# A change to a kernel

A Trainium2 kernel in raw Bass. Each change is traced through the code before it is run; then its result is given, and at the end why.

## The inputs

From the reference program:

~~~python
D_MODEL = 1024
BATCH = 1
SEQ = 256
DEPTH = 1
N_META = 16
CONV_CH = D_MODEL
CONV_WIDTH = 31
RET_HEADS = 4
RET_DK = 256
RET_DV = 512
RET_CHUNK = 128
ROPE_BASE = 10000.0
COLS_CONV = 2 * CONV_CH
COLS_Q = RET_HEADS * RET_DK
COLS_K = RET_HEADS * RET_DK
COLS_V = RET_HEADS * RET_DV
COLS_G = RET_HEADS * RET_DV
COLS_GATE = 2 * D_MODEL
PROJ_COLS = COLS_CONV + COLS_Q + COLS_K + COLS_V + COLS_G + COLS_GATE
N_EXPERTS = 32
TOP_K = 4
D_EXPERT = D_MODEL
SWIGLU_LIMIT = 7.0
SWIGLU_ALPHA = 1.702
EXPERT_BLOCK = 128
EPS = 1e-5
kernel_name = "hybrid_conv_retention_moe_block"
_drawn_inputs = setup_inputs
def setup_inputs(seed: int = 0) -> dict:
    key = jax.random.key(seed)
    ks = jax.random.split(key, 24)
    f32 = jnp.float32
    nrm = lambda k, shape, scale: jax.random.normal(k, shape, f32) * scale
    gain = lambda k, shape: 1.0 + 0.02 * jax.random.normal(k, shape, f32)
    return {
        "x": jax.random.normal(ks[0], (BATCH, SEQ, D_MODEL), f32),
        "meta_tokens": nrm(ks[1], (N_META, D_MODEL), 1.0),
        "norm_mix_w": gain(ks[2], (DEPTH, D_MODEL)),
        "w_in": nrm(ks[3], (DEPTH, D_MODEL, PROJ_COLS), D_MODEL ** -0.5),
        "conv_dw_w": nrm(ks[4], (DEPTH, CONV_WIDTH, CONV_CH), CONV_WIDTH ** -0.5),
        "conv_dw_b": nrm(ks[5], (DEPTH, CONV_CH), 0.02),
        "conv_ln_w": gain(ks[6], (DEPTH, CONV_CH)),
        "conv_ln_b": nrm(ks[7], (DEPTH, CONV_CH), 0.02),
        "w_conv_out": nrm(ks[8], (DEPTH, CONV_CH, D_MODEL), CONV_CH ** -0.5),
        "b_conv_out": nrm(ks[9], (DEPTH, D_MODEL), 0.02),
        "ret_gn_w": gain(ks[10], (DEPTH, RET_HEADS * RET_DV)),
        "w_ret_out": nrm(ks[11], (DEPTH, RET_HEADS * RET_DV, D_MODEL), (RET_HEADS * RET_DV) ** -0.5),
        "w_mix_out": nrm(ks[12], (DEPTH, D_MODEL, D_MODEL), D_MODEL ** -0.5),
        "norm_ffn_w": gain(ks[13], (DEPTH, D_MODEL)),
        "w_router": nrm(ks[14], (DEPTH, D_MODEL, N_EXPERTS), D_MODEL ** -0.5),
        "b_router": nrm(ks[15], (DEPTH, N_EXPERTS), 0.01),
        "w_gate_up": nrm(ks[16], (DEPTH, N_EXPERTS, D_MODEL, 2 * D_EXPERT), D_MODEL ** -0.5),
        "b_gate_up": nrm(ks[17], (DEPTH, N_EXPERTS, 2 * D_EXPERT), 0.02),
        "w_down": nrm(ks[18], (DEPTH, N_EXPERTS, D_EXPERT, D_MODEL), D_EXPERT ** -0.5),
        "b_down": nrm(ks[19], (DEPTH, N_EXPERTS, D_MODEL), 0.02),
        "norm_final_w": gain(ks[20], (D_MODEL,)),
    }
def setup_inputs(seed=0):
    import zlib
    import numpy as np
    out = dict(_drawn_inputs(seed))
    spreads = {}
    factors = {'b_gate_up': 5.497, 'b_down': 6.367, 'norm_final_w': 2.958}
    for name, (base, spread) in spreads.items():
        noise = np.random.default_rng([zlib.crc32(name.encode()), seed]).standard_normal(out[name].shape)
        drawn = base * np.exp(spread * noise) if base else spread * noise
        out[name] = __import__('jax').numpy.asarray(drawn.astype(out[name].dtype))
    for name, factor in factors.items():
        out[name] = (out[name] * factor).astype(out[name].dtype)
    return out
~~~

## The kernel

This version passes the check below. Parts that the changes do not touch are left out, as marked.

~~~python
from contextlib import ExitStack
import concourse.bass as bass
from concourse import mybir
F32 = mybir.dt.float32
I32 = mybir.dt.int32
U32 = mybir.dt.uint32
R32 = mybir.dt.float32r
BF16 = mybir.dt.bfloat16
ALU = mybir.AluOpType
ACT = mybir.ActivationFunctionType
AX_X = mybir.AxisListType.X
P = 128
D = 1024
KC = D // P
META = 16
REAL = 256
TT = REAL // P
TALL = META + REAL
TAPS = 31
PADL = TAPS - 1 - META
HEADS = 4
DK = 256
# ... lines 23 to 34 stand in the diff
EPS = 1e-5
LIMIT = 7.0
# ... lines 37 to 41 left out
        self.eng, self.sem, self.base, self.n = eng, sem, 0, 0
# ... lines 43 to 45 left out
    def wait(self, back=0):
# ... lines 47 to 53 left out
def build_block(nc, a, out):
    with ExitStack() as ctx:
        def sb(name, shape, dt=F32):
            return ctx.enter_context(nc.sbuf_tensor(name, shape, dt))
        def sem(name):
            return ctx.enter_context(nc.semaphore(name))
        pb = ctx.enter_context(nc.psum_tensor("pb", [P, 8, 512], F32))
        ring = sb("ring", [P, 6, KC, UNIT])
# ... lines 62 to 65 left out
        ubuf = sb("ubuf", [P, KC * (PADL + TALL)])
        scratch = sb("scratch", [P, 11268])
        whi = sb("whi", [P, HS, HW], R32)
        wlo = sb("wlo", [P, HS, HW], R32)
        bias3 = sb("bias3", [P, 3 * D], BF16)
        pick_e = sb("pick_e", [P, SLOTS], BF16)
        eid = sb("eid", [P, SLOTS])
        par = sb("par", [P, NPAR])
        ident = sb("ident", [P, P])
        ones = sb("ones", [P, P])
        before = sb("before", [P, P])
        iota_s = sb("iota_s", [P, SLOTS])
# ... lines 78 to 81 left out
        stat = sb("stat", [P, 24])
        wt = sb("wt", [P, 32, 2])
        topi = sb("topi", [P, TT, 8], U32)
        onehot = sb("onehot", [P, TT, SLOTS], BF16)
        table = sb("table", [1, MAXB + 1], I32)
        nblocks = sb("nblocks", [1, 2], I32)
# ... lines 88 to 90 left out
        upad = ubuf[:, :].rearrange("p (a b) -> p a b", a=KC)
        yret = ubuf[:, 0:KC * REAL].rearrange("p (a b) -> p a b", a=KC)
        pair_at = [0]
        def pair_of(rows, n):
            views = [parts[0:rows, pair_at[0] + c * n:pair_at[0] + (c + 1) * n] for c in range(2)]
# ... lines 96 to 107 stand in the diff
            n = 1
            for s in shape:
                n *= s
            v = flat[:, at[0]:at[0] + n]
# ... lines 112 to 137 left out
        junk1 = dflat[:, 5 * D + 384:6 * D + 384]
        sq = flat[:, 0:KC * REAL].rearrange("p (a b) -> p a b", a=KC)
        sga = rT[:, 0:KC, :]
        sgb = rT[:, KC:2 * KC, :]
        rflat = rT[:, :, :].rearrange("p a b -> p (a b)")
# ... lines 143 to 154 stand in the diff
        lg, mask, gdense, slot = (tmp(TT, NE) for _ in range(4))
        top, topf, gate4 = tmp(TT, 8), tmp(TT, TOPK), tmp(TT, TOPK)
        assert at[0] <= 4096
        xres = flat[:, 4096:4096 + TT * D].rearrange("p (a b) -> p a b", a=TT)
        x3 = flat[:, 8192:8192 + PARTS * TT * D // 2].bitcast(BF16).rearrange("p (q a b) -> p q a b", q=PARTS, a=TT)
# ... lines 160 to 167 left out
        e_in = [sem(f"e_in{s}") for s in range(6)]
# ... lines 169 to 188 left out
            sem(n) for n in ("yr_done", "sga_done", "sgb_done", "gb_done", "vm_done", "merged"))
# ... lines 190 to 223 stand in the diff
        RET = ((4, 5), (2, 5), (0, 9), (4, 6))
        GATES = ((2, 6), (0, 10), (4, 7), (2, 7))
        CONV = ((0, 11), (4, 8))
        MIX = ((2, 8), (4, 9))
# ... lines 228 to 235 stand in the diff
            def load(s, src, u):
                cols_ = slice(u * UNIT, u * UNIT + UNIT) if isinstance(u, int) else bass.ds(u * UNIT, UNIT)
                sp.dma_start(ring[:, s, :, :], src[:, :, cols_]).then_inc(landed[s], 16)
            xr = a["x"][0].rearrange("(t p) n -> p t n", p=P)
            sp.dma_start(hm[0:META, :], a["meta_tokens"]).then_inc(meta_in, 16)
            sp.dma_start(hx[:, 0, :], xr[:, 0, :]).then_inc(x_in, 16)
            sp.dma_start(wmb, a["norm_mix_w"][0:1, :].to_broadcast([P, D])).then_inc(wmb_in, 16)
            sp.dma_start(hx[:, 1, :], xr[:, 1, :]).then_inc(x_in, 16)
# ... lines 244 to 256 left out
            sp.wait_ge(m_lop, 16)
            load(1, w_in, U_G + 1)
            with sp.Fori(0, HEADS - 1) as h:
                sp.wait_ge(m_lop, 6 * h + 18)
                load(2, w_in, h + (U_Q + 1))
                sp.wait_ge(m_lop, 6 * h + 20)
                load(3, w_in, h + (U_K + 1))
                sp.wait_ge(m_lov, 6 * h + 2)
                load(4, w_in, 2 * h + (U_V + 2))
                sp.wait_ge(m_lov, 6 * h + 4)
                load(5, w_in, 2 * h + (U_V + 3))
                sp.wait_ge(m_lov, 6 * h + 6)
# ... lines 269 to 281 stand in the diff
                    load(slots + c, srcs[c], units[c])
# ... lines 283 to 292 left out
            pair(CONV[1][0], (w_co, w_co), (2, 3), 46, 44)
# ... lines 294 to 334 stand in the diff
                sp.dma_start(outr[:, t, :], osb[:, t, :]).then_inc(out_in, 16)
            sp.wait_ge(out_in, 16 * TT)
        @block.gpsimd
        def _(pool):
            pool.memset(ident[:, :], 0.0).then_inc(consts, 1)
            pool.memset(ones[:, :], 1.0).then_inc(consts, 1)
            pool.memset(before[:, :], 1.0).then_inc(consts, 1)
# ... lines 342 to 360 left out
            for t in range(3):
                rows = META if t == 2 else P
# ... lines 363 to 386 left out
            def head(h, last):
# ... lines 388 to 407 left out
                rsqrt(stat[:, 18:20], stat[:, 16:18], 2).then_inc(gp_done, 1)
# ... lines 409 to 414 left out
            rsqrt(stat[:, 18:20], stat[:, 16:18], TT).then_inc(lnp_done, 1)
            for g in range(UC):
                m_low(GATES[g][0] + 1, 1, 2 * (M_GATES + 2 * g) + 3)
            for t in range(TT):
                pool.wait_ge(vr_done, 4 + t)
# ... lines 420 to 440 stand in the diff
        @block.tensor
        def _(pe):
            def copyT(o, i, n):
                return pe.transpose(o, i, ident[0:n, 0:n])
# ... lines 445 to 580 left out
            for t in range(TT):
# ... lines 582 to 584 left out
                                    start=(k == 0), stop=(k == KC - 1))
# ... lines 586 to 595 stand in the diff
                    for n in range(PARTS * TT):
# ... lines 597 to 640 stand in the diff
            gather()
            pe.wait_ge(h2_done, 4)
            for t in range(TT):
                for c in range(2):
                    pe.matmul(pb[:, 2 * t + c, :], ident[:, :], hx[:, t, c * 512:(c + 1) * 512],
# ... lines 646 to 704 stand in the diff
            rows = {0: a["conv_dw_w"][0].rearrange("w (c p) -> (w c) p", p=P)}
            sc.dma_start(prow[:, 0, :], rows[0][0:P, :]).then_inc(par_in, 16)
            sc.dma_start(prow[0:TAPS * KC - P, 1, :], rows[0][P:TAPS * KC, :]).then_inc(par_in, 16)
# ... lines 708 to 711 left out
            for t in range(3):
# ... lines 713 to 719 left out
                sc.activation(junk1[0:rows_, :], hm[0:META, :] if t == 2 else hx[:, t, :], ACT.Square,
                              accum_out=stat[0:rows_, t:t + 1]).then_inc(sq_done, 1)
# ... lines 722 to 838 left out
            for t in range(TT):
                sc.wait_ge(xn_done, 4 + t)
                sc.activation(x3[:, 0, t, :], xn2[:, t, :], ACT.Copy).then_inc(x3_rdy, 1)
            for t in range(TT):
                sc.wait_ge(x2t, t + 1)
                sc.activation(xn2T[:, :, t * P:(t + 1) * P],
                              pb[:, 4 + 2 * t:6 + 2 * t, :].rearrange("p b (k n) -> p (b k) n", n=P),
                              ACT.Copy).then_inc(x2e, 1)
            sc.wait_ge(xr_rdy, 1)
            sc.activation(x3[:, 1, :, :], xres[:, :, :], ACT.Copy).then_inc(x3_rdy, 1)
            for t in range(TT):
                sc.wait_ge(shift_done, t + 1)
# ... lines 851 to 907 stand in the diff
                    sc.wait_ge(sq_done, 5 + t)
                sc.activation(junk2, pb[:, 2 * t:2 * t + 2, :].rearrange("p a b -> p (a b)"), ACT.Square,
                              accum_out=stat[:, t:t + 1]).then_inc(sq_done, 1)
        @block.vector
        def _(dve):
            def variance(t, rows, n):
                dve.wait_ge(sq_done, n)
                dve.tensor_scalar(stat[0:rows, 3 + t:4 + t], stat[0:rows, t:t + 1], 1.0 / D, EPS, ALU.mult,
                                  ALU.add).then_inc(vr_done, 1)
            dve.memset(bias3[3 * NE:P, :], 0.0).then_inc(zeroed, 1)
# ... lines 918 to 922 left out
            for t in range(3):
                rows = META if t == 2 else P
# ... lines 925 to 928 left out
            for t in range(3):
                dve.wait_ge(colse, t + 1)
                if t < 2:
                    src = pb[:, 4 + 2 * t:6 + 2 * t, :].rearrange("p b (k n) -> p (b k) n", n=P)
                    tok = slice(META + t * P, META + (t + 1) * P)
                else:
                    src = pb[:, 1, 0:KC * META].rearrange("p (k n) -> p k n", n=META)
# ... lines 936 to 1124 left out
            half = MAXB // 2
# ... lines 1126 to 1132 left out
            dve.memset(table[0:1, 0:1], 0).then_inc(table_done, 1)
            dve.tensor_copy(table[0:1, 1:MAXB + 1], tabf[0:1, :]).then_inc(table_done, 1)
            dve.tensor_scalar(nblocks[:, 1:2], pend[0:1, NE - 1:NE], -1.0, None, ALU.add).then_inc(table_done, 1)
            dve.tensor_copy(nblocks[:, 0:1], pend[0:1, NE - 1:NE]).then_inc(table_done, 1)
# ... lines 1137 to 1151 stand in the diff
                do(dve.tensor_scalar(gate4[:, t, :], gate4[:, t, :], stat[:, 12 + t:13 + t], None, ALU.mult))
                do(dve.tensor_tensor(hot4[:, t], hot4[:, t], gate4[:, t, :].rearrange("p (k o) -> p k o", o=1)
# ... lines 1154 to 1232 stand in the diff
                dve.wait_ge(pow_done, 6 + t)
                dve.scalar_tensor_tensor(out=osb[:, t, :], in0=pb[:, 2 * t:2 * t + 2, :].rearrange("p a b -> p (a b)"),
                                         scalar=stat[:, 6 + t:7 + t], in1=nwb[:, 1, :], op0=ALU.mult,
                                         op1=ALU.mult).then_inc(out_rdy, 1)
NAMES = ["x", "meta_tokens", "norm_mix_w", "w_in", "conv_dw_w", "conv_dw_b", "conv_ln_w", "conv_ln_b", "w_conv_out",
         "b_conv_out", "ret_gn_w", "w_ret_out", "w_mix_out", "norm_ffn_w", "w_router", "b_router", "w_gate_up",
         "b_gate_up", "w_down", "b_down", "norm_final_w"]
def shape_tables():
# ... lines 1241 to 1243 left out
    ang = (inv[:, None] * np.arange(TALL, dtype=f)[None, :]).astype(f)
    lg = np.log1p(-np.exp2(-5.0 - np.arange(HEADS)))
    n = np.arange(TALL)[None, :] - np.arange(P)[:, None]
    dec = np.where(n[:, None, :] >= 0, np.exp(lg[None, :, None] * np.maximum(n, 0)[:, None, :]), 0.0) * DK ** -0.5
# ... lines 1248 to 1253 stand in the diff
    from concourse.bass_utils import run_bass_kernel_spmd as run
# ... lines 1255 to 1261 stand in the diff
    out = nc.dram_tensor("out_0", (1, REAL, D), F32, kind="ExternalOutput").ap()
    build_block(nc, aps, out)
    return run(nc, [arrays], core_ids=[0]).results[0]["out_0"]
~~~

## The check

Each version is built for the chip and then run in the instruction-level simulator with its race detector on. The run must end, and the outputs must be finite and agree with the reference within bounds. A version can fail by a data race, a semaphore race, a deadlock, NaN or inf, wrong values, a read of memory that it has not written, or a refusal by the build. The simulator fills memory that was never written with NaN and refuses most reads of bytes that still belong to an earlier tile.

## Change 1, to the kernel above

~~~diff
--- before.py
+++ after.py
@@ -23,12 +23,12 @@
 DV = 512
 VC = DV // P
 UNIT = 256
+HID = 512
 NE = 32
 TOPK = 4
 SLOTS = 64
 MAXB = 48
-STEPS = D // UNIT
-HALVES = 6
+LOADS = 12
 HW = KC * UNIT // 2
 HS = 4
 PARTS = 3
@@ -96,12 +96,11 @@
             pair_at[0] += 2 * n
             return views
         nhi, nlo = (v.rearrange("p (k n) -> p k n", k=KC) for v in pair_of(P, KC * TALL))
-        pair_at[0] = 0
-        xhi, xlo = (v.rearrange("p (k n) -> p k n", k=KC) for v in pair_of(P, KC * SLOTS))
-        ahi, alo = (v.rearrange("p (k n) -> p k n", k=2) for v in pair_of(P, 2 * SLOTS))
-        yhi, ylo = pair_of(SLOTS, D)
-        gslot = stat[0:SLOTS, 21:22]
-        hotT = pair_of(SLOTS, REAL)[0]
+        gslot = stat[:, 21:22]
+        xT = ubuf[:, 0:512].rearrange("p (k n) -> p k n", k=KC)
+        actT = ubuf[:, 512:1024].rearrange("p (s c n) -> p s c n", s=2, c=4)
+        ysb = ubuf[:, 1024:1536]
+        hotT = ubuf[:, 1536:1536 + REAL]
         flat = scratch[:, :]
         at = [0]
         def tmp(*shape):
@@ -143,12 +142,12 @@
         lnd = flat[:, KC * REAL:(KC + 1) * REAL].rearrange("p (t n) -> p t n", t=TT)
         brows = rflat[0:3 * NE, 0:3 * D]
         gatehot = flat[:, 0:TT * SLOTS].rearrange("p (a b) -> p a b", a=TT)
-        hg = flat[0:SLOTS, 256:256 + UNIT]
-        hu = flat[0:SLOTS, 512:512 + UNIT]
-        sig = flat[0:SLOTS, 768:768 + UNIT]
-        act = flat[0:SLOTS, 1024:1024 + UNIT]
-        gates = flat[0:SLOTS, 1280:1280 + REAL]
+        hg = flat[0:SLOTS, 256:256 + HID]
+        hu = flat[0:SLOTS, 768:768 + HID]
+        sig = flat[0:SLOTS, 1280:1280 + HID]
+        gates = flat[:, 1792:1792 + REAL]
         pick = flat[:, 2048:3072]
+        act = pick[0:SLOTS, :].rearrange("p (s n) -> p s n", s=2)
         at[0] = 3072
         wr = tmp(KC, NE)
         brb, nblk, pend = tmp(NE), tmp(NE), tmp(NE)
@@ -190,34 +189,26 @@
         h2_done, x2t, x2e, lgt, route = sem("h2_done"), sem("x2t"), sem("x2e"), sem("lgt"), sem("route")
         shift_done, wt_done, route_step = sem("shift_done"), sem("wt_done"), sem("route_step")
         exp_done, rank_done, table_done = sem("exp_done"), sem("rank_done"), sem("table_done")
+        rank_step = sem("rank_step")
         w_used = sem("w_used")
-        hi_done = sem("hi_done")
-        lo_v, lo_p = sem("lo_v"), sem("lo_p")
         lgt_read = sem("lgt_read")
+        hid_done = sem("hid_done")
         min_rdy, clip_rdy, sig_rdy, prod_rdy, act_rdy = (
             sem(n) for n in ("min_rdy", "clip_rdy", "sig_rdy", "prod_rdy", "act_rdy"))
-        turned, ahi_rdy, alo_rdy = sem("turned"), sem("ahi_rdy"), sem("alo_rdy")
-        yhi_rdy, ylo_rdy, ght_done, gslot_rdy, hotT_rdy = (
-            sem(n) for n in ("yhi_rdy", "ylo_rdy", "ght_done", "gslot_rdy", "hotT_rdy"))
-        hot_rdy, gathered, xhi_rdy, xlo_rdy = sem("hot_rdy"), sem("gathered"), sem("xhi_rdy"), sem("xlo_rdy")
-        gh_rdy, sel_rdy, slot_step = sem("gh_rdy"), sem("sel_rdy"), sem("slot_step")
+        turned, at_rdy = sem("turned"), sem("at_rdy")
+        down_done, y_rdy, scat_done = sem("down_done"), sem("y_rdy"), sem("scat_done")
+        ght_done, gslot_rdy, hotT_rdy = sem("ght_done"), sem("gslot_rdy"), sem("hotT_rdy")
+        hot_rdy, gathered, xt_rdy = sem("hot_rdy"), sem("gathered"), sem("xt_rdy")
+        gh_rdy, sel_rdy, sel_used, slot_step = sem("gh_rdy"), sem("sel_rdy"), sem("sel_used"), sem("slot_step")
         zeroed, x3_rdy, xr_rdy, b3_step = sem("zeroed"), sem("x3_rdy"), sem("xr_rdy"), sem("b3_step")
         acc_done, fin, out_rdy, out_in = sem("acc_done"), sem("fin"), sem("out_rdy"), sem("out_in")
         w_in = a["w_in"][0].rearrange("(k p) n -> p k n", p=P)
         w_co = a["w_conv_out"][0].rearrange("(k p) n -> p k n", p=P)
         w_ro = a["w_ret_out"][0].rearrange("(k p) n -> p k n", p=P)
         w_mo = a["w_mix_out"][0].rearrange("(k p) n -> p k n", p=P)
-        w_gu = a["w_gate_up"][0]
-        w_dn = a["w_down"][0]
-        LAST = slice(0, HW // 2)
-        def gate_src(e, q, up):
-            c0 = (D if up else 0) + q * UNIT
-            return w_gu[bass.ds(e, 1), :, c0:c0 + UNIT].rearrange("o (k p) n -> p (o k) n", p=P)
-        def down_src(e, q):
-            return w_dn[bass.ds(e, 1), q * UNIT:(q + 1) * UNIT, :].rearrange("o (k p) n -> p (o k) n", p=P)
-        def lo_count(b, k):
-            q, h = divmod(k, HALVES)
-            return 20 * b + (5 * q + h + 1) if h < 4 else 8 * b + (2 * q + h - 3)
+        w_gu, w_dn = a["w_gate_up"], a["w_down"]
+        def expert_src(e, of, i):
+            return of[bass.ds(e, 1), i, :, :].rearrange("o p n -> p (o n)")
         UC = D // UNIT
         U_A, U_B = 0, UC
         U_Q, U_K, U_V, U_G, U_GA, U_GB = 2 * UC, 3 * UC, 4 * UC, 6 * UC, 8 * UC, 9 * UC
@@ -228,8 +219,8 @@
         M_HEADS, M_GATES = 2 * UC, 2 * UC + 6 * HEADS
         def m_raw(s, c):
             return ring[:, s, :, :].rearrange("p a b -> p (a b)")[:, c * HW:(c + 1) * HW]
-        def raw_half(k):
-            return ring[:, k // 2 % 6, :, :].rearrange("p a b -> p (a b)")[:, k % 2 * HW:(k % 2 + 1) * HW]
+        def unit_at(n):
+            return ring[:, n % 6, :, :].rearrange("p a b -> p (a b)").rearrange("p (k n) -> p k n", k=2)
         block = ctx.enter_context(nc.Block())
         @block.sync
         def _(sp):
@@ -269,13 +260,8 @@
                 load(0, w_in, 2 * h + (U_G + 2))
                 sp.wait_ge(m_lop, 6 * h + 22)
                 load(1, w_in, 2 * h + (U_G + 3))
-            def unit(e_prev, e, j):
-                q, kind = divmod(j, 3)
-                dst = ring[:, j % 6, :, :]
-                if kind == 2:
-                    dst = dst.rearrange("p a b -> p (a b)").rearrange("p (a b) -> p a b", a=2)
-                src = gate_src(e, q, kind) if kind < 2 else down_src(e if q else e_prev, q - 1 if q else STEPS - 1)
-                sp.dma_start(dst, src).then_inc(e_in[j % 6], 16)
+            def unit(n, e, of, i):
+                sp.dma_start(ring[:, n % 6, :, :].rearrange("p a b -> p (a b)"), expert_src(e, of, i)).then_inc(e_in[n % 6], 16)
             def pair(slots, srcs, units, full_a, full_b):
                 for c in range(2):
                     sp.wait_ge(a_full if c == 0 or not full_b else b_full, full_b if c and full_b else full_a)
@@ -294,41 +280,44 @@
             pair(MIX[0][0], (w_mo, w_mo), (0, 1), 48, 46)
             sp.wait_ge(a_full, 50)
             sp.wait_ge(b_full, 48)
-            unit(0, 0, 0)
-            unit(0, 0, 1)
+            unit(0, 0, w_gu, 0)
+            unit(1, 0, w_gu, 1)
             pair(MIX[1][0], (w_mo, w_mo), (2, 3), 52, 50)
             sp.dma_start(wr, a["w_router"][0].rearrange("(k p) n -> p k n", p=P)).then_inc(rout_in, 16)
             sp.dma_start(brb, a["b_router"][0:1, :].to_broadcast([P, NE])).then_inc(rout_in, 16)
             sp.dma_start(nwb[:, 0, :], a["norm_ffn_w"][0:1, :].to_broadcast([P, D])).then_inc(nwb_in, 16)
             sp.dma_start(nwb[:, 1, :], a["norm_final_w"].rearrange("(o n) -> o n", o=1)[0:1, :]
                          .to_broadcast([P, D])).then_inc(nwb_in, 16)
-            def slot_free(b, j):
-                k = 2 * (j - 6) + 1
-                if j % 3 == 2:
-                    sp.wait_ge(w_used, 24 * b + (HS + k + 1))
-                else:
-                    sp.wait_ge(lo_v, lo_count(b, k))
             sp.wait_ge(a_full, 54)
-            unit(0, 0, 2)
-            unit(0, 0, 3)
+            unit(2, 0, w_gu, 2)
+            unit(3, 0, w_gu, 3)
             sp.wait_ge(b_full, 52)
-            unit(0, 0, 4)
-            unit(0, 0, 5)
+            unit(4, 0, w_gu, 4)
+            unit(5, 0, w_gu, 5)
             sp.wait_ge(table_done, 4)
             nb = sp.value_load(nblocks[0:1, 0:1], min_val=NE, max_val=MAXB - 1)
             before_last = sp.value_load(nblocks[0:1, 1:2], min_val=NE - 1, max_val=MAXB - 2)
+            def reload(b, i, e, of, j):
+                sp.wait_ge(w_used, LOADS * b + (i - 1))
+                unit(4 + i, e, of, j)
             with sp.Fori(0, before_last) as b:
                 e0 = sp.value_load(table[0:1, bass.ds(b + 1, 1)], min_val=0, max_val=NE - 1)
                 e1 = sp.value_load(table[0:1, bass.ds(b + 2, 1)], min_val=0, max_val=NE - 1)
-                for j in range(6, 18):
-                    slot_free(b, j)
-                    unit(e0, e0 if j < 12 else e1, j % 12)
+                for i in (2, 3):
+                    reload(b, i, e0, w_gu, 4 + i)
+                for i in (4, 5):
+                    reload(b, i, e0, w_dn, i - 4)
+                for i in (6, 7, 8, 9):
+                    reload(b, i, e1, w_gu, i - 6)
+                for i in (10, 11):
+                    reload(b, i, e0, w_dn, i - 8)
+                for i in (12, 13):
+                    reload(b, i, e1, w_gu, i - 8)
             el = sp.value_load(table[0:1, bass.ds(nb, 1)], min_val=0, max_val=NE - 1)
-            for j in range(6, 12):
-                slot_free(before_last, j)
-                unit(el, el, j)
-            slot_free(before_last, 14)
-            unit(el, el, 2)
+            for i in (2, 3):
+                reload(before_last, i, el, w_gu, 4 + i)
+            for i in (4, 5, 6, 7):
+                reload(before_last, i, el, w_dn, i - 4)
             outr = out[0].rearrange("(t p) n -> p t n", p=P)
             for t in range(TT):
                 sp.wait_ge(out_rdy, t + 1)
@@ -420,21 +409,6 @@
                 rsqrt(stat[:, 6 + t:7 + t], stat[:, 3 + t:4 + t], 1).then_inc(pow_done, 1)
             pool.wait_ge(x3_rdy, TT + 1)
             pool.tensor_tensor(xres[:, :, :], xres[:, :, :], x3[:, 1, :, :], ALU.subtract).then_inc(xr_rdy, 1)
-            pool.wait_ge(table_done, 4)
-            nb = pool.value_load(nblocks[0:1, 0:1], min_val=NE, max_val=MAXB - 1)
-            def low(b, k):
-                cols_ = slice(HW // 2, HW) if k % HALVES == 5 else slice(0, HW)
-                pool.wait_ge(hi_done, 24 * b + (k + 1))
-                pool.tensor_tensor(wlo[:, k % HS, cols_], raw_half(k)[:, cols_], whi[:, k % HS, cols_].bitcast(F32),
-                                   ALU.subtract).then_inc(lo_p, 1)
-            with pool.Fori(0, nb) as b:
-                for k in range(STEPS * HALVES):
-                    if k % HALVES > 3:
-                        low(b, k)
-            for c, cols_ in enumerate((slice(0, HW), slice(HW // 2, HW))):
-                pool.wait_ge(hi_done, 24 * nb + (c + 1))
-                pool.tensor_tensor(wlo[:, c, cols_], raw_half(4 + c)[:, cols_], whi[:, c, cols_].bitcast(F32),
-                                   ALU.subtract).then_inc(lo_p, 1)
             for t in range(TT):
                 pool.wait_ge(vr_done, 6 + t)
                 rsqrt(stat[:, 6 + t:7 + t], stat[:, 3 + t:4 + t], 1).then_inc(pow_done, 1)
@@ -586,10 +560,10 @@
                 ins.then_inc(lgt, 1)
             pe.wait_ge(route, 2)
             pe.wait_ge(lgt_read, 2)
-            pe.matmul(pb[:, 6, 0:NE], before[:, :], mask[:, 0, :], start=True, stop=True).then_inc(w_used, 1)
-            pe.matmul(pb[:, 6, NE:2 * NE], before[:, :], mask[:, 1, :], start=True, stop=False).then_inc(w_used, 1)
-            pe.matmul(pb[:, 6, NE:2 * NE], ones[:, :], mask[:, 0, :], start=False, stop=True).then_inc(w_used, 1)
-            pe.matmul(pb[:, 6, 2 * NE:3 * NE], ones[:, :], mask[:, 0, :], start=True, stop=False).then_inc(w_used, 1)
+            pe.matmul(pb[:, 6, 0:NE], before[:, :], mask[:, 0, :], start=True, stop=True).then_inc(rank_step, 1)
+            pe.matmul(pb[:, 6, NE:2 * NE], before[:, :], mask[:, 1, :], start=True, stop=False).then_inc(rank_step, 1)
+            pe.matmul(pb[:, 6, NE:2 * NE], ones[:, :], mask[:, 0, :], start=False, stop=True).then_inc(rank_step, 1)
+            pe.matmul(pb[:, 6, 2 * NE:3 * NE], ones[:, :], mask[:, 0, :], start=True, stop=False).then_inc(rank_step, 1)
             pe.matmul(pb[:, 6, 2 * NE:3 * NE], ones[:, :], mask[:, 1, :], start=False, stop=True).then_inc(rank_done, 1)
             def gather():
                 for k in range(KC):
@@ -597,44 +571,64 @@
                         ins = pe.matmul(pb[:, 7, k * SLOTS:(k + 1) * SLOTS], x3[:, n % PARTS, n // PARTS, k * P:(k + 1) * P],
                                         onehot[:, n // PARTS, :], start=(n == 0), stop=(n == PARTS * TT - 1))
                 ins.then_inc(gathered, 1)
-            def split_product(pairs, stop):
-                ins = None
-                for m, (x, y) in enumerate(((0, 0), (0, 1), (1, 0))):
-                    for o, st, mv in pairs:
-                        ins = pe.matmul(o, st[x], mv[y], start=False, stop=(stop and m == 2), skip_group_check=True)
+            def loaded(n, turn):
+                pe.wait_ge(e_in[n % 6], 32 * turn + 16 * (1 + n // 6))
+            def hidden(s, n0, turn, n=None):
+                bank = 4 + s
+                if n is not None:
+                    pe.wait_ge(min_rdy, n)
+                    pe.wait_ge(clip_rdy, n)
+                for u in range(2):
+                    pe.matmul(pb[u * SLOTS:(u + 1) * SLOTS, bank, :], pick_e[:, :],
+                              bias3[:, u * D + s * HID:u * D + (s + 1) * HID],
+                              start=True, stop=False, skip_group_check=True)
+                for i in range(4):
+                    loaded(n0 + i, turn)
+                    w = unit_at(n0 + i)
+                    for k in range(2):
+                        for u in range(2):
+                            ins = pe.matmul(pb[u * SLOTS:(u + 1) * SLOTS, bank, :], xT[:, 2 * i + k, :],
+                                            w[:, k, u * HID:(u + 1) * HID], start=False,
+                                            stop=(i == 3 and k == 1), skip_group_check=True)
+                    ins.then_inc(w_used, 1)
+            def turn_act(s, n):
+                pe.wait_ge(act_rdy, n)
+                for c in range(4):
+                    o, i = pb[:, 7, c * SLOTS:(c + 1) * SLOTS], act[:, s, c * P:(c + 1) * P]
+                    if c:
+                        ins = pe.transpose(o, i, ident[0:SLOTS, 0:SLOTS])
+                    else:
+                        pe.matmul(o, i, ident[0:SLOTS, 0:SLOTS], start=True, stop=True)
+                ins.then_inc(turned, 1)
+            def down(s, n0, turn):
+                for i in range(2):
+                    loaded(n0 + i, turn)
+                    w = unit_at(n0 + i)
+                    for k in range(2):
+                        for c in range(2):
+                            ins = pe.matmul(pb[c * SLOTS:(c + 1) * SLOTS, 6, :], actT[:, s, 2 * i + k, :],
+                                            w[:, k, c * HID:(c + 1) * HID], start=False,
+                                            stop=(s == 1 and i == 1 and k == 1), skip_group_check=True)
+                    ins.then_inc(w_used, 1)
                 return ins
-            def low_ready(b, k):
-                pe.wait_ge(lo_v if k % HALVES < 4 else lo_p, lo_count(b, k))
-            def hidden(b, k, stop):
-                up = k % HALVES // 2
-                low_ready(b, k)
-                for r in range(KC // 2):
-                    c = k % 2 * (KC // 2) + r
-                    mv = [w[:, k % HS, r * UNIT:(r + 1) * UNIT] for w in (whi, wlo)]
-                    ins = split_product([(pb[0:SLOTS, 4, up * UNIT:(up + 1) * UNIT], (xhi[:, c, :], xlo[:, c, :]), mv)],
-                                        stop and r == KC // 2 - 1)
-                ins.then_inc(w_used, 1)
-            def down(k, stop):
-                st = (ahi[:, k % 2, :], alo[:, k % 2, :])
-                split_product([(pb[0:SLOTS, 5 + c, :], st, [w[:, k % HS, c * 512:(c + 1) * 512] for w in (whi, wlo)])
-                               for c in range(2)], stop).then_inc(w_used, 1)
-            def turn_act(n):
-                pe.wait_ge(act_rdy, n + 1)
+            def down_bias():
                 for c in range(2):
-                    ins = pe.matmul(pb[:, 7, c * SLOTS:(c + 1) * SLOTS], act[:, c * P:(c + 1) * P],
-                                    ident[0:SLOTS, 0:SLOTS], start=True, stop=True)
-                ins.then_inc(turned, 1)
+                    ins = pe.matmul(pb[c * SLOTS:(c + 1) * SLOTS, 6, :], pick_e[:, :],
+                                    bias3[:, 2 * D + c * HID:2 * D + (c + 1) * HID],
+                                    start=True, stop=False, skip_group_check=True)
+                ins.then_inc(sel_used, 1)
             def turn_gates():
                 for t in range(TT):
-                    ins = pe.matmul(pb[0:SLOTS, 7, t * P:(t + 1) * P], gatehot[:, t, :], ident[:, :],
-                                    start=True, stop=True)
+                    for c in range(2):
+                        ins = pe.matmul(pb[c * SLOTS:(c + 1) * SLOTS, 7, t * P:(t + 1) * P], gatehot[:, t, :], ident[:, :],
+                                        start=True, stop=True, skip_group_check=True)
                 ins.then_inc(ght_done, 1)
             def scatter(stop):
                 for t in range(TT):
-                    for n in range(4):
-                        c, part = n // 2, (yhi, ylo)[n % 2]
-                        ins = pe.matmul(pb[:, 2 * t + c, :], hotT[:, t * P:(t + 1) * P], part[:, c * 512:(c + 1) * 512],
-                                        start=False, stop=stop and n % 2 == 1, skip_group_check=True)
+                    for c in range(2):
+                        rows = slice(c * SLOTS, (c + 1) * SLOTS)
+                        ins = pe.matmul(pb[:, 2 * t + c, :], hotT[rows, t * P:(t + 1) * P], ysb[rows, :],
+                                        start=False, stop=stop, skip_group_check=True)
                 return ins
             pe.wait_ge(x3_rdy, TT + PARTS - 1)
             pe.wait_ge(hot_rdy, 2)
@@ -646,59 +640,41 @@
                               start=True, stop=False, skip_group_check=True)
             pe.wait_ge(b3_step, 6)
             pe.wait_ge(zeroed, 1)
-            pe.wait_ge(gh_rdy, 1)
-            pe.wait_ge(xlo_rdy, 1)
-            turn_gates()
             pe.wait_ge(table_done, 4)
-            nb = pe.value_load(nblocks[0:1, 0:1], min_val=NE, max_val=MAXB - 1)
-            with pe.Fori(0, nb) as b:
-                for q in range(STEPS):
-                    k = q * HALVES
-                    if q == 0:
-                        pe.wait_ge(xlo_rdy, b + 1)
-                        pe.wait_ge(sel_rdy, b + 1)
-                    pe.wait_ge(clip_rdy, 4 * b + (q + 1))
-                    pe.matmul(pb[0:SLOTS, 4, :], pick_e[:, :],
-                              bias3[:, 0:2 * D].rearrange("p (u n) -> p u n", u=2)[:, :, q * UNIT:(q + 1) * UNIT],
-                              start=True, stop=False, skip_group_check=True)
-                    hidden(b, k, False)
-                    hidden(b, k + 1, True)
-                    if q == 0:
-                        pe.wait_ge(hotT_rdy, b + 1)
-                    turn_act(4 * b + (q + 1))
-                    hidden(b, k + 2, False)
-                    hidden(b, k + 3, True)
-                    if q == 3:
-                        pe.wait_ge(hot_rdy, 2 * b + 4)
-                        pe.wait_ge(alo_rdy, 4 * b + (q + 1))
-                        gather()
-                        pe.wait_ge(hotT_rdy, b + 1)
-                        pe.wait_ge(ylo_rdy, b + 1)
-                        scatter(False)
-                    pe.wait_ge(alo_rdy, 4 * b + (q + 1))
-                    if q == 1:
-                        pe.wait_ge(ylo_rdy, b + 1)
-                        for c in range(2):
-                            pe.matmul(pb[0:SLOTS, 5 + c, :], pick_e[:, :], bias3[:, 2 * D + c * 512:2 * D + (c + 1) * 512],
-                                      start=True, stop=False, skip_group_check=True)
-                    low_ready(b, k + 4)
-                    down(k + 4, False)
-                    pe.wait_ge(lo_v, 20 * b + (5 * q + 5))
-                    low_ready(b, k + 5)
-                    down(k + 5, q == 0)
-                    if q == 3:
-                        pe.wait_ge(gh_rdy, 2 * b + 3)
-                        pe.wait_ge(xlo_rdy, b + 2)
-                        turn_gates()
-            pe.wait_ge(hotT_rdy, nb + 1)
-            turn_act(4 * nb + 1)
-            pe.wait_ge(alo_rdy, 4 * nb + 1)
-            pe.wait_ge(lo_p, 8 * nb + 1)
-            down(4, False)
-            pe.wait_ge(lo_v, 20 * nb + 1)
-            pe.wait_ge(lo_p, 8 * nb + 2)
-            down(5, True)
-            pe.wait_ge(ylo_rdy, nb + 1)
+            last = pe.value_load(nblocks[0:1, 1:2], min_val=NE - 1, max_val=MAXB - 2)
+            pe.wait_ge(xt_rdy, 1)
+            pe.wait_ge(sel_rdy, 1)
+            hidden(0, 0, 0)
+            def first_half(b, more):
+                hidden(1, 4, b, 2 * b + 1)
+                if more:
+                    pe.wait_ge(hot_rdy, 2 * b + 4)
+                    gather()
+                pe.wait_ge(hotT_rdy, b + 1)
+                pe.wait_ge(y_rdy, b + 1)
+                scatter(False).then_inc(scat_done, 1)
+                if more:
+                    pe.wait_ge(xt_rdy, b + 2)
+                turn_act(0, 2 * b + 1)
+                down_bias()
+                pe.wait_ge(at_rdy, 2 * b + 1)
+                down(0, 8, b)
+                pe.wait_ge(gh_rdy, 2 * b + 2)
+                turn_gates()
+            def second_half(b, n0):
+                pe.wait_ge(gslot_rdy, b + 1)
+                turn_act(1, 2 * b + 2)
+                pe.wait_ge(at_rdy, 2 * b + 2)
+                down(1, n0, b)
+            with pe.Fori(0, last) as b:
+                first_half(b, True)
+                pe.wait_ge(sel_rdy, b + 2)
+                hidden(0, 10, b, 2 * b + 2)
+                second_half(b, 14)
+            first_half(last, False)
+            second_half(last, 10)
+            pe.wait_ge(hotT_rdy, last + 2)
+            pe.wait_ge(y_rdy, last + 2)
             scatter(True).then_inc(acc_done, 1)
         @block.scalar
         def _(sc):
@@ -851,57 +827,38 @@
                 sc.activation(gate4[:, t, :], gate4[:, t, :], ACT.Exp, accum_out=stat[:, 10 + t:11 + t]).then_inc(exp_done, 1)
             sc.wait_ge(xr_rdy, 2)
             sc.activation(x3[:, 2, :, :], xres[:, :, :], ACT.Copy).then_inc(x3_rdy, 1)
-            def tokens(n):
-                sc.wait_ge(gathered, n)
-                sc.activation(xhi[:, :, :], pb[:, 7, :].rearrange("p (k n) -> p k n", n=SLOTS), ACT.Copy).then_inc(xhi_rdy, 1)
-            tokens(1)
             sc.wait_ge(table_done, 4)
-            nb = sc.value_load(nblocks[0:1, 0:1], min_val=NE, max_val=MAXB - 1)
-            def high(b, k):
-                if k % 2 == 0:
-                    sc.wait_ge(e_in[k // 2 % 6], 32 * b + 16 * (1 + k // 12))
-                sc.wait_ge(w_used, 24 * b + (k + 1))
-                sc.activation(whi[:, k % HS, :], raw_half(k), ACT.Copy).then_inc(hi_done, 1)
+            last = sc.value_load(nblocks[0:1, 1:2], min_val=NE - 1, max_val=MAXB - 2)
             def sigmoid(n):
-                sc.wait_ge(min_rdy, n)
+                sc.wait_ge(min_rdy, n + 1)
                 sc.activation(sig, hg, ACT.Sigmoid, scale=ALPHA).then_inc(sig_rdy, 1)
-            def act_high(n):
+            def act_turned(s, n):
                 sc.wait_ge(turned, n)
-                sc.activation(ahi[:, :, :], pb[:, 7, 0:2 * SLOTS].rearrange("p (k n) -> p k n", n=SLOTS),
-                              ACT.Copy).then_inc(ahi_rdy, 1)
-            def slot_gates(n):
-                sc.wait_ge(ght_done, n)
-                sc.activation(gates, pb[0:SLOTS, 7, 0:REAL], ACT.Copy, accum_out=gslot).then_inc(gslot_rdy, 1)
-            def out_high(b):
-                sc.wait_ge(w_used, 24 * b + (HS + 6))
-                sc.activation(yhi[:, :], pb[0:SLOTS, 5:7, :].rearrange("p a b -> p (a b)"), ACT.Copy, scale=gslot).then_inc(yhi_rdy, 1)
-            with sc.Fori(0, nb) as b:
+                sc.activation(actT[:, s, :, :], pb[:, 7, 0:4 * SLOTS].rearrange("p (c n) -> p c n", n=SLOTS),
+                              ACT.Copy).then_inc(at_rdy, 1)
+            def slot_gates(b):
+                sc.wait_ge(ght_done, b + 1)
+                sc.wait_ge(hotT_rdy, b + 1)
+                sc.activation(gates, pb[:, 7, 0:REAL], ACT.Copy, accum_out=gslot).then_inc(gslot_rdy, 1)
+            def weigh(b, used):
+                sc.wait_ge(w_used, used)
+                sc.wait_ge(scat_done, b + 1)
+                sc.wait_ge(gslot_rdy, b + 1)
+                sc.activation(ysb, pb[:, 6, :], ACT.Copy, scale=gslot).then_inc(y_rdy, 1)
+            sigmoid(1)
+            with sc.Fori(0, last) as b:
                 sc.activation(stat[:, 20:21], mhalf[:, :], ACT.Sigmoid)
-                for q in range(STEPS):
-                    k = q * HALVES
-                    high(b, k)
-                    sigmoid(4 * b + (q + 1))
-                    high(b, k + 1)
-                    if q == 0:
-                        slot_gates(b + 1)
-                    high(b, k + 2)
-                    if q == 1:
-                        out_high(b)
-                    high(b, k + 3)
-                    high(b, k + 4)
-                    act_high(4 * b + (q + 1))
-                    high(b, k + 5)
-                    if q == 3:
-                        tokens(b + 2)
-            sigmoid(4 * nb + 1)
-            slot_gates(nb + 1)
-            act_high(4 * nb + 1)
-            sc.wait_ge(e_in[2], 32 * nb + 16)
-            for k in (4, 5):
-                sc.wait_ge(w_used, 24 * nb + (k - 3))
-                sc.activation(whi[:, k % HS, :], raw_half(k), ACT.Copy).then_inc(hi_done, 1)
-            sc.wait_ge(w_used, 24 * nb + (HS + 2))
-            sc.activation(yhi[:, :], pb[0:SLOTS, 5:7, :].rearrange("p a b -> p (a b)"), ACT.Copy, scale=gslot).then_inc(yhi_rdy, 1)
+                sigmoid(2 * b + 2)
+                act_turned(0, 2 * b + 1)
+                slot_gates(b)
+                act_turned(1, 2 * b + 2)
+                sigmoid(2 * b + 3)
+                weigh(b, LOADS * b + 16)
+            sigmoid(2 * last + 2)
+            act_turned(0, 2 * last + 1)
+            slot_gates(last)
+            act_turned(1, 2 * last + 2)
+            weigh(last, LOADS * last + 12)
             sc.wait_ge(acc_done, 1)
             for t in range(TT):
                 if t:
@@ -1137,15 +1094,17 @@
             def pick_rows(b):
                 col = tabf[:, b:b + 1] if isinstance(b, int) else tabf[:, bass.ds(b, 1)]
                 dve.tensor_scalar(pick_e[:, :], eid[:, :], col, None, ALU.is_equal).then_inc(sel_rdy, 1)
-            def tokens_low(n):
-                dve.wait_ge(xhi_rdy, n)
-                dve.tensor_tensor(xlo[:, :, :], pb[:, 7, :].rearrange("p (k n) -> p k n", n=SLOTS),
-                                  xhi[:, :, :].bitcast(F32), ALU.subtract).then_inc(xlo_rdy, 1)
-            dve.memset(gatehot[:, :, :], 0.0).then_inc(gh_rdy, 1)
-            dve.memset(act, 0.0).then_inc(act_rdy, 1)
+            def tokens(n):
+                dve.wait_ge(gathered, n)
+                dve.tensor_copy(xT, pb[:, 7, :].rearrange("p (k n) -> p k n", n=SLOTS)).then_inc(xt_rdy, 1)
             dve.wait_ge(eid_in, 16)
             pick_rows(0)
-            tokens_low(1)
+            dve.wait_ge(gathered, 1)
+            dve.memset(hg, 0.0).then_inc(min_rdy, 1)
+            dve.memset(hu, 0.0).then_inc(clip_rdy, 1)
+            tokens(1)
+            dve.memset(ysb, 0.0).then_inc(y_rdy, 1)
+            dve.memset(hotT, 0.0).then_inc(hotT_rdy, 1)
             for t in range(TT):
                 dve.wait_ge(exp_done, t + 1)
                 do(dve.reciprocal(stat[:, 12 + t:13 + t], stat[:, 10 + t:11 + t]))
@@ -1154,79 +1113,50 @@
                                      .to_broadcast([P, TOPK, NE]), ALU.mult))
                 do(dve.tensor_reduce(gdense[:, t, :], hot4[:, t].rearrange("p k e -> p e k"), AX_X, ALU.add))
             dve.wait_ge(table_done, 4)
-            nb = dve.value_load(nblocks[0:1, 0:1], min_val=NE, max_val=MAXB - 1)
-            def low(b, k):
-                dve.wait_ge(hi_done, 24 * b + (k + 1))
-                dve.tensor_tensor(wlo[:, k % HS, :], raw_half(k), whi[:, k % HS, :].bitcast(F32),
-                                  ALU.subtract).then_inc(lo_v, 1)
-            def last_low(b, k):
-                dve.wait_ge(hi_done, 24 * b + (k + 1))
-                dve.tensor_tensor(wlo[:, k % HS, LAST], raw_half(k)[:, LAST], whi[:, k % HS, LAST].bitcast(F32),
-                                  ALU.subtract).then_inc(lo_v, 1)
-            def activate(n, used, half=None):
+            last = dve.value_load(nblocks[0:1, 1:2], min_val=NE - 1, max_val=MAXB - 2)
+            def gate_rows(n, e):
+                for t in range(TT):
+                    dve.tensor_scalar(gatehot[:, t, :], iota_s[:, :], slot[:, t, e:e + 1] if isinstance(e, int) else slot[:, t, bass.ds(e, 1)],
+                                      gdense[:, t, e:e + 1] if isinstance(e, int) else gdense[:, t, bass.ds(e, 1)],
+                                      ALU.is_equal, ALU.mult).then_inc(gh_rdy, 1)
+                dve.wait_ge(gh_rdy, 2 * n + 2)
+            def next_rows(n, e):
+                dve.wait_ge(hot_rdy, 2 * n)
+                dve.tensor_scalar(iota_s[:, :], iota_s[:, :], float(SLOTS), None, ALU.add).then_inc(slot_step, 1)
+                dve.wait_ge(slot_step, n)
+                for t in range(TT):
+                    dve.tensor_scalar(onehot[:, t, :], iota_s[:, :], slot[:, t, bass.ds(e, 1)], None,
+                                      ALU.is_equal).then_inc(hot_rdy, 1)
+            def activate(s, n, used):
                 dve.wait_ge(w_used, used)
-                dve.wait_ge(act_rdy, n)
-                dve.tensor_scalar(hg, pb[0:SLOTS, 4, 0:UNIT], LIMIT, None, ALU.min).then_inc(min_rdy, 1)
-                dve.tensor_scalar(hu, pb[0:SLOTS, 4, UNIT:2 * UNIT], -LIMIT, LIMIT, ALU.max, ALU.min).then_inc(clip_rdy, 1)
-                if half:
-                    low(*half)
-                    low(half[0], half[1] + 1)
+                dve.tensor_scalar(hg, pb[0:SLOTS, 4 + s, :], LIMIT, None, ALU.min).then_inc(min_rdy, 1)
+                dve.tensor_scalar(hu, pb[SLOTS:P, 4 + s, :], -LIMIT, LIMIT, ALU.max, ALU.min).then_inc(clip_rdy, 1)
                 dve.wait_ge(sig_rdy, n)
                 dve.tensor_tensor(sig, sig, hg, ALU.mult).then_inc(prod_rdy, 1)
-                dve.wait_ge(clip_rdy, n)
+                dve.wait_ge(clip_rdy, n + 1)
                 dve.wait_ge(prod_rdy, n)
-                dve.scalar_tensor_tensor(out=act, in0=hu, scalar=1.0, in1=sig, op0=ALU.add,
+                dve.scalar_tensor_tensor(out=act[:, s, :], in0=hu, scalar=1.0, in1=sig, op0=ALU.add,
                                          op1=ALU.mult).then_inc(act_rdy, 1)
-            def slots_hot(n):
-                dve.wait_ge(gslot_rdy, n)
-                dve.tensor_scalar(hotT[:, :], pb[0:SLOTS, 7, 0:REAL], 0.0, None, ALU.is_gt).then_inc(hotT_rdy, 1)
-            def act_low(n):
-                dve.wait_ge(ahi_rdy, n)
-                dve.tensor_tensor(alo[:, :, :], pb[:, 7, 0:2 * SLOTS].rearrange("p (k n) -> p k n", n=SLOTS),
-                                  ahi[:, :, :].bitcast(F32), ALU.subtract).then_inc(alo_rdy, 1)
-            def out_low(n):
-                dve.wait_ge(yhi_rdy, n)
-                dve.scalar_tensor_tensor(out=ylo[:, :], in0=pb[0:SLOTS, 5:7, :].rearrange("p a b -> p (a b)"), scalar=gslot,
-                                         in1=yhi[:, :].bitcast(F32), op0=ALU.mult, op1=ALU.subtract).then_inc(ylo_rdy, 1)
-            with dve.Fori(0, nb) as b:
-                e = dve.value_load(table[0:1, bass.ds(b + 1, 1)], min_val=0, max_val=NE - 1)
+            def slots_hot(b):
+                dve.wait_ge(gslot_rdy, b + 1)
+                dve.tensor_scalar(hotT, gates, 0.0, None, ALU.is_gt).then_inc(hotT_rdy, 1)
+            gate_rows(0, 0)
+            second = dve.value_load(table[0:1, 2:3], min_val=0, max_val=NE - 1)
+            next_rows(1, second)
+            activate(0, 1, 4)
+            with dve.Fori(0, last) as b:
                 e1 = dve.value_load(table[0:1, bass.ds(b + 2, 1)], min_val=0, max_val=NE - 1)
-                for q in range(STEPS):
-                    k = q * HALVES
-                    activate(4 * b + (q + 1), 24 * b + (HS + k - 2), (b, k))
-                    if q == 0:
-                        slots_hot(b + 1)
-                    low(b, k + 2)
-                    low(b, k + 3)
-                    if q == 1:
-                        out_low(b + 1)
-                    act_low(4 * b + (q + 1))
-                    last_low(b, k + 5)
-                    if q == 1:
-                        dve.wait_ge(ght_done, b + 1)
-                        dve.wait_ge(gh_rdy, 2 * b + 1)
-                        for t in range(TT):
-                            dve.tensor_scalar(gatehot[:, t, :], iota_s[:, :], slot[:, t, bass.ds(e, 1)],
-                                              gdense[:, t, bass.ds(e, 1)], ALU.is_equal, ALU.mult).then_inc(gh_rdy, 1)
-                        dve.wait_ge(gh_rdy, 2 * b + 3)
-                        dve.wait_ge(hot_rdy, 2 * b + 2)
-                        dve.tensor_scalar(iota_s[:, :], iota_s[:, :], float(SLOTS), None, ALU.add).then_inc(slot_step, 1)
-                        dve.wait_ge(slot_step, b + 1)
-                        dve.wait_ge(gathered, b + 1)
-                        for t in range(TT):
-                            dve.tensor_scalar(onehot[:, t, :], iota_s[:, :], slot[:, t, bass.ds(e1, 1)], None,
-                                              ALU.is_equal).then_inc(hot_rdy, 1)
-                    if q == 3:
-                        dve.wait_ge(w_used, 24 * b + (HS + 19))
-                        pick_rows(b + 1)
-                        tokens_low(b + 2)
-            activate(4 * nb + 1, 24 * nb + (HS - 2))
-            slots_hot(nb + 1)
-            act_low(4 * nb + 1)
-            dve.wait_ge(hi_done, 24 * nb + 2)
-            dve.tensor_tensor(wlo[:, 1, LAST], raw_half(5)[:, LAST], whi[:, 1, LAST].bitcast(F32),
-                              ALU.subtract).then_inc(lo_v, 1)
-            out_low(nb + 1)
+                e2 = dve.value_load(table[0:1, bass.ds(b + 3, 1)], min_val=0, max_val=NE - 1)
+                activate(1, 2 * b + 2, LOADS * b + 8)
+                tokens(b + 2)
+                dve.wait_ge(sel_used, b + 1)
+                pick_rows(b + 1)
+                slots_hot(b)
+                gate_rows(b + 1, e1)
+                next_rows(b + 2, e2)
+                activate(0, 2 * b + 3, LOADS * b + 14)
+            activate(1, 2 * last + 2, LOADS * last + 8)
+            slots_hot(last)
             for t in range(TT):
                 variance(t, P, 6 + t)
             for t in range(TT):
@@ -1248,6 +1178,10 @@
     rows = np.arange(P)
     eid = np.where(rows < 3 * NE, rows % NE, -1).astype(f)[:, None].repeat(SLOTS, 1)
     return {"eid": np.ascontiguousarray(eid), "cos": np.cos(ang).astype(f), "sin": np.sin(ang).astype(f), "decay": np.ascontiguousarray(dec.astype(f))}
+def expert_units(w_gate_up, w_down):
+    gu = w_gate_up[0].reshape(NE, 4, 2, P, 2, 2, HID).transpose(0, 5, 1, 3, 2, 4, 6).reshape(NE, 8, P, 2 * D)
+    dn = w_down[0].reshape(NE, 4, 2, P, D).transpose(0, 1, 3, 2, 4).reshape(NE, 4, P, 2 * D)
+    return {"w_gate_up": gu, "w_down": dn}
 def kernel(**inputs):
     import numpy as np
     import concourse.bacc as bacc
@@ -1255,7 +1189,8 @@
     nc = bacc.Bacc("TRN2", target_bir_lowering=False, num_devices=1)
     arrays, aps = {}, {}
     tables = shape_tables()
-    for name in NAMES + list(tables):
+    tables.update(expert_units(np.asarray(inputs["w_gate_up"]), np.asarray(inputs["w_down"])))
+    for name in dict.fromkeys(NAMES + list(tables)):
         arr = np.ascontiguousarray(tables[name] if name in tables else inputs[name])
         arrays[f"in_{name}"] = arr
         aps[name] = nc.dram_tensor(f"in_{name}", arr.shape, mybir.dt.from_np(arr.dtype), kind="ExternalInput").ap()
~~~

### Trace

1. The hunks, in order.
- Constants: `HID` and `LOADS` come in; `STEPS` and `HALVES` go.
- Buffers: `xT`, `actT`, `ysb`, `hotT` are fp32 views of `ubuf`. `gslot` takes 128 rows. `hu`, `sig`, `gates` move within `flat`, `hg` is widened in place, and `act` lies on `pick`.
- Semaphores: split-product ones go; `rank_step`, `hid_done`, `at_rdy`, `down_done`, `scat_done`, `xt_rdy`, `sel_used` and `y_rdy` come.
- SP: whole expert units in a host-made layout, ring slot `n % 6`.
- Pool: its expert loop goes.
- PE: fp32 matmuls straight from `ring`; banks 4 and 5 hidden, 6 down, 7 turns and gather, 0-3 sum.
- ACT and DVE: loops rewritten.
- Host: `expert_units`.

2. Does the host layout match the matmuls? Gate-up dims `(NE,4,2,P,2,2,HID)` are e, i, k, p, u, s, h. `transpose(0,5,1,3,2,4,6)` gives e, s, i, p, k, u, h, so unit 4s+i holds 2·2·512 = 2048 columns. `unit_at` views them as k=2 by 1024, and `w[:, k, u * HID:(u + 1) * HID]` picks u. The contraction row is (2i+k)·128+p, matching `xT[:, 2 * i + k, :]`. For down, unit 2s+i meets `actT[:, s, 2 * i + k, :]`: row s·512+(2i+k)·128 on both sides. The bias slice `u * D + s * HID` agrees too.

3. Do loads arrive in consumption order? Per trip PE consumes n=4..7, 8, 9, 10..13, 14, 15. SP loads n=4+i: 6, 7 are gate-up 6, 7 of e0; 8, 9 are down 0, 1; 10..13 are gate-up 0..3 of e1; 14, 15 are down 2, 3 of e0; 16, 17 are gate-up 4, 5 of e1, which are n=4, 5 of the next trip. Count for n=16: 32b+48; next trip n=4: 32(b+1)+16, equal. Tail: n=8..11 are down 0..3, and `second_half(last, 10)` takes 10, 11. Order holds.

4. Can a reload overwrite a unit in use? Unit n is finished at `w_used` = 12b+n+1. Reload i replaces unit i-2 and waits `LOADS * b + (i - 1)`. Exact. `rank_step` took over the four former `w_used` increments, so the count starts at zero. After `hidden(0,0,0)` it is 4; the trip marks are 12b+8, +10, +14, +16, and the tail ends at 12·last+12. `activate` (4, 12b+8, 12b+14) and `weigh` (12b+16, 12·last+12) use those values.

5. Are banks 4 and 5 free when rewritten? The `hg` memset makes `min_rdy` 1, so activate n makes it n+1; `clip_rdy` likewise. Bank 5 at trip b waits for 2b+1, which is activate 2b, its last reader (b=0: the memset, after `gathered`). Bank 4 waits for 2b+2, activate 2b+1. Both PSUM reads are therefore complete before the `start=True` bias matmuls.

6. Bank 7: gather, then `xt_rdy` b+2, then `turn_act(0)`, then `at_rdy` 2b+1, then `turn_gates`, then `gslot_rdy` b+1, then `turn_act(1)`, then `at_rdy` 2b+2, then the next gather. Every handover has a wait. Repeated `start=True` there clears bits and not data, as the Trainium skill's PSUM page states, and nothing accumulates across the regions.

7. Bank 6: `down_bias` follows `pe.wait_ge(y_rdy, b + 1)`, which is `weigh(b-1)` (b=0: the DVE memset). The two column halves occupy different quadrants, so each `start=True` clears only its own bits. Rank results were there earlier; `table_done` 4 comes before.

8. Could `scatter` let two row tiles write one bank? The bank is `2 * t + c` and the rows follow c: banks 0 and 2 take rows 0-63, banks 1 and 3 rows 64-127, on every trip. The Trainium skill's PSUM page warns only of different row tiles in one bank, which does not arise. The full-height identity seed precedes in issue order, and matmuls complete in program order.

9. Does the scattered data belong together? At trip b the waits are `hotT_rdy` b+1 and `y_rdy` b+1, both block b-1 (zeros at b=0). `slots_hot(b)` needs `gslot_rdy` b+1, whose `turn_gates` stands after the scatter. `weigh(b)` waits `scat_done` b+1. `slot_gates` overwrites `gates` only after `hotT_rdy` b+1. The final scatter waits last+2 on both.

10. Expert and slot tables. Start: `gate_rows(0, 0)` at iota 0..63, then `next_rows(1, second)` with `table[2]`, block 1; the initial `onehot` was consumed, since `gathered` 1 was awaited. In trip b, `gate_rows(b + 1, e1)` reads iota stage b+1, then stage b+2 serves block b+2. `gh_rdy` 2b+4 and `hot_rdy` 2b+4 match. Last trip b=last-1 reads table index last+2 = nb+1, at most 48 of 49; the earlier loop's `b + 2` reached the same index.

11. Pick rows: `hidden(1)` and `down_bias` use block b, then `sel_used` b+1 frees `pick_e`, then `sel_rdy` b+2 gates `hidden(0,10)`. `xT` is rewritten after the gather that follows `hidden(1)`.

12. Deadlock? Trip b: PE `hidden(1)`; DVE min of activate 2b+2; ACT sigmoid 2b+2; PE gather; DVE tokens; PE turn; ACT `actT`; PE down and gates; ACT `slot_gates`; DVE `slots_hot`, gate rows, next rows; PE `hidden(0,10)`; DVE activate 2b+3 beside PE `turn_act(1)`; ACT `weigh`. Each wait looks back in this list. ACT's `act_turned(1)` precedes `sigmoid(2b+3)`, and `turn_act(1)` needs only act 2b+2. No cycle.

13. `activate` lost `dve.wait_ge(act_rdy, n)`. After activate 2b+3 the loop goes straight to 2b+4, whose clip overwrites `hu` while the earlier `scalar_tensor_tensor` may still read it. Both are on VectorE, strict FIFO: the reader streams ahead of the writer over the same element order, and `hg` is covered by `prod_rdy`. ACT's rewrite of `sig` follows `min_rdy` of a later VectorE instruction, so the reader has finished. What remains is a WAR on one FIFO queue. The RAW cases, which the skill's VectorE page warns of, keep waits: `sig_rdy`, `prod_rdy`, `clip_rdy` n+1. The skill does not say how a race detector counts this WAR, so some risk stays.

14. Operands: `hu` reads PSUM rows 64-127 and writes rows 0-63, a single PSUM input. `scalar_tensor_tensor` inputs start at partition 0. Outputs start at 0 or 64. `ubuf` has 8·286 = 2288 columns against 1792 used.

15. `act` on `pick`, and the memset of `hg` and `hu` over 256:1280 before the `hot4` updates: the placements of `hot4` and `tabf` are in left-out lines. The printed `tmp` region starts at 3072, clear of both.

16. Nothing printed fails. The riskiest new access is fp32 matmul reading `ring` directly against reload, closed by `sp.wait_ge(w_used, LOADS * b + (i - 1))`. The remaining doubts are the dropped `act_rdy` wait (race) and the unseen `hot4` and `tabf` places (values). A pass is forecast.

Verdict before the run: it passes the check (chance of passing: 80 in 100).

### Result

The version failed with a data race.

~~~text
RaceCondition: Single-core race (core 0)
WRITE(scratch) without proper synchronization with prior op READ(scratch) which is DVE instruction #480, but this WRITE is only synchronized with DVE instructions through #479.
Prior Instruction I-4831 : DVE TensorScalarPtr wait:S[prod_rdy]>=1 out=[dt.float32@scratch_set+2048:[[11268, 64], [1, 512]]] in=[dt.float32@scratch_set+768:[[11268, 64], [1, 512]], 1, dt.float32@scratch_set+1280:[[11268, 64], [1, 512]]] op0=AluOpType.add reverse0=False op1=AluOpType.mult reverse1=False apply_transpose=False is_tensor_scalar_addr=False is_scalar_tensor_tensor=True is_tensor_tensor_scan=False negate_second_output=False  update:S[act_rdy]++1
Current Instruction I-4873 : DVE TensorScalarPtr out=[dt.float32@scratch_set+768:[[11268, 64], [1, 512]]] in=[dt.float32@pb_set+264704:[[4096, 64], [1, 512]], -7, 7] op0=AluOpType.max reverse0=False op1=AluOpType.min reverse1=False apply_transpose=False is_tensor_scalar_addr=False is_scalar_tensor_tensor=False is_tensor_tensor_scan=False negate_second_output=False  update:S[clip_rdy]++1
~~~

## Trying a fix

Step 13 names this dropped `act_rdy` wait. I-4831 is DVE #480, the first `activate`, reading `hu` at column 768. I-4873 clips bank 5 into `hu` and is ordered only through #479, the product. One wait closing `activate` covers every call.

~~~diff
--- before.py
+++ after.py
@@ -1138,4 +1138,5 @@
                 dve.scalar_tensor_tensor(out=act[:, s, :], in0=hu, scalar=1.0, in1=sig, op0=ALU.add,
                                          op1=ALU.mult).then_inc(act_rdy, 1)
+                dve.wait_ge(act_rdy, n)
             def slots_hot(b):
                 dve.wait_ge(gslot_rdy, b + 1)
~~~

The memset of `act` is gone, so activate n brings `act_rdy` to exactly n, and n=1, 2b+2, 2b+3 and 2·last+2 run without a gap. Each later write of `hg`, `hu` or `sig` then follows the last read. The wait looks only at an earlier instruction of its own queue, so no deadlock arises. The left-out places of `hot4` and `tabf`, or a second fault behind this one, remain the risk. Chance of passing: 77 in 100.

The patched version passed the check.

The pass confirms that this pair was the fault and that it hid no second one that the check finds. The wait is a real ordering and cures what the detector reports, though the version was not run on a chip. It stands earlier than the clip needs: whatever VectorE runs after `activate` also waits for its last instruction. No other place needs mending, and nothing else of the change is given up.

## Why change 1 failed

The rule of this race detector: a VectorE write over an earlier VectorE read needs a wait or an explicit drain between them. Before the change `dve.wait_ge(act_rdy, n)` gave it.

On a chip the Trainium skill's VectorE page speaks for checker only: by its held() model, which it calls a model, the clip reads PSUM from quadrant 2 just after the `hg` instruction read quadrant 0, so it starts only when all earlier Vector instructions have finished. Not run on a chip.

The trace in hindsight. Step 13 found the pair and then closed it wrongly: "the reader streams ahead of the writer over the same element order". It took FIFO order as enough, left the detector's rule for this WAR open, yet forecast a pass. The removed `dve.wait_ge(act_rdy, n)` and its priming `dve.memset(act, 0.0)` were printed. At b = 0 `w_used` 8 leads back to `hidden(1, 4, b, 2 * b + 1)`, whose `min_rdy` and `clip_rdy` of 1 come from the memsets; `turn_act(0, 2 * b + 1)`, which waits on `act_rdy`, comes later. Following that path would have shown that no completion of the first activation is on it.

The step also argued that ACT may rewrite `sig` because `min_rdy` comes from a later VectorE instruction, "so the reader has finished". Here the increment of the later VectorE instruction does cover the earlier reader on its strict FIFO queue; the printed message does not report this pair. In the patched version the wait that closes `activate` stands before the next call's `hg` instruction, so that wait orders the rewrite too.

The step did not apply the held() rule, which would have separated the chip's behaviour from the detector's. The counts in steps 3 to 5 and 10 recount correctly.

To carry over. When a change removes a same-engine semaphore wait before a scratch buffer is rewritten, follow every remaining wait back to see whether one implies completion of the buffer's last reader. VectorE queue order alone does not satisfy this race detector, even where the chip would hold the writer.
